# A change to a kernel

A Trainium2 kernel in raw Bass. Each change is traced through the code before it is run; then its result is given, and at the end why.

## The inputs

From the reference program:

~~~python
D_MODEL = 1024
BATCH = 1
SEQ = 256
DEPTH = 2
CHUNK = 64
GDN_HEADS = 8
GDN_DK = 128
GDN_DV = 128
GDN_CONV = 4
GDN_QK = GDN_HEADS * GDN_DK
GDN_V = GDN_HEADS * GDN_DV
GDN_IN = 2 * GDN_QK + 2 * GDN_V + 2 * GDN_HEADS
GDN_DT_MIN = 1e-3
GDN_DT_MAX = 1e-1
S5_GROUP = 16
S5_GROUPS = D_MODEL // S5_GROUP
S5_STATE = 64
S5_DT_MIN = 1e-3
S5_DT_MAX = 1e-1
D_FF = 11 * D_MODEL // 4
N_EXPERTS = 8
TOP_K = 2
D_FF_EXPERT = D_FF // 2
N_EVEN = (DEPTH + 1) // 2
N_ODD = DEPTH // 2
ALPHA = (2 * DEPTH) ** 0.25
BETA_INIT = (8 * DEPTH) ** -0.25
LN_EPS = 1e-5
NORM_EPS = 1e-6
DEPTH_2 = 1
PLE_DIM = 256
CONV_WIDTH = D_MODEL // 2
CONV_HEADS = 8
CONV_K = 3
SGU_WIDTH = D_MODEL // 2
SGU_HEADS = 8
SGU_HEAD_DIM = SGU_WIDTH // SGU_HEADS
CHUNK_2 = 128
MIX_WIDTH = CONV_WIDTH + SGU_WIDTH
IN_PROJ_WIDTH = 3 * CONV_WIDTH + 2 * SGU_WIDTH
N_GROUPS = 4
EXPERTS_PER_GROUP = 8
TOP_K_INNER = 2
D_EXPERT = D_MODEL // 2
EPS = 1e-6
_drawn_inputs = setup_inputs
def setup_inputs(seed=0):
    out = dict(first_inputs(seed))
    for name, value in second_inputs(seed + 1).items():
        if name != "x":
            out[name + "_2"] = value
    return out
def setup_inputs(seed=0):
    import zlib
    import numpy as np
    out = dict(_drawn_inputs(seed))
    spreads = {}
    factors = {'gdn_norm_g': 2.873,
     's5_lam_re': 8.0,
     's5_b_re': 3.083,
     's5_c_re': 3.142,
     'moe_b_router': 8.0,
     'g_sgu_2': 3.185,
     'b_group_2': 6.615,
     'b_router_2': 3.582,
     'g_ple_2': 7.891}
    for name, (base, spread) in spreads.items():
        noise = np.random.default_rng([zlib.crc32(name.encode()), seed]).standard_normal(out[name].shape)
        drawn = base * np.exp(spread * noise) if base else spread * noise
        out[name] = jnp.asarray(drawn.astype(out[name].dtype))
    for name, factor in factors.items():
        out[name] = (out[name] * factor).astype(out[name].dtype)
    return out
~~~

## The kernel

This version passes the check below. Parts that the changes do not touch are left out, as marked.

~~~python
from contextlib import ExitStack
from typing import NamedTuple
import numpy as np
import concourse.bass as bass
from concourse import mybir
F32 = mybir.dt.float32
F32R = mybir.dt.float32r
I32 = mybir.dt.int32
U32 = mybir.dt.uint32
ALU = mybir.AluOpType
ACT = mybir.ActivationFunctionType
AX = mybir.AxisListType
P = 128
SEQ, D = 256, 1024
HALVES, DC = SEQ // P, D // P
# ... lines 16 to 26 left out
EXPERTS, SLOTS1 = 8, 128
# ... lines 28 to 34 left out
UNIT = 4096
# ... lines 36 to 45 left out
        self.sem, self.n = sem, 0
# ... lines 47 to 50 left out
def program(nc, I, out, upto="all"):
    ctx = ExitStack()
    with ctx:
# ... lines 54 to 56 left out
        def sem(name):
            if name not in sems:
                sems[name] = ctx.enter_context(nc.semaphore(name))
            return sems[name]
# ... lines 61 to 65 left out
        (cum, negm, blk, first64, last64, before, ones, upto_t, blk32, half_mask, lvl4, lvl5,
# ... lines 67 to 71 left out
        psum = ctx.enter_context(nc.psum_tensor("psum", [P, 8, 512], F32))
        bank = [psum[:, i, :] for i in range(8)]
# ... lines 74 to 88 left out
        cs = Carver(small, 0, 56)
        stats = cs(HALVES, 2, 6)
        mv = cs(HALVES, 2)
        rstd = cs(HALVES, 1)
        rtmp = cs(HALVES, 1)
        g_cols = cs(3, DC)
        cs = Carver(front, 0, UNIT - 16 * P)
        w_ba = cs(DC, 16)
        conv_w = cs(QKV, TAPS)
        a_log, dt_bias = cs(HEADS), cs(HEADS)
        norm_g = cs(P)
        ba = cs(HALVES, 16)
        g_t, beta, sp_t, sp_a = (cs(HALVES, HEADS) for _ in range(4))
        rn = cs(HALVES, 2 * HEADS)
        gc, eg, kd_s, kb_s, kbg_s, rq_s = (cs(HALVES, HEADS) for _ in range(6))
        s_scale = cs(2 * HALVES, HEADS)
        oms, of = cs(HALVES, HEADS), cs(HALVES, HEADS)
        conv2_w = cs(CW // P, CONV2_TAPS)
        b_sp = cs(SGU_HEADS)
# ... lines 108 to 113 stand in the diff
        w_r2, b_r2 = cs(DC, GROUPS2 + EXPERTS2), cs(GROUPS2 + EXPERTS2)
        WORK, FFN_R_AT, K0_AT, SPLIT_AT, SPLIT = 30208, 20480, 26944, 9664, 4 * D + 4 * UNIT
        GX_AT = QKV * (2 * SEQ + TAPS - 1) + 2 * D
        GW_AT = GX_AT + D
        with nc.sbuf_tensor("sb_ring", [P, RING, UNIT], F32) as ring, \
                nc.sbuf_tensor("sb_xT", [P, DC, SEQ], F32) as xT, \
                nc.sbuf_tensor("sb_lnp", [P, 2, D], F32) as lnp, \
                nc.sbuf_tensor("sb_work", [P, WORK], F32) as work:
            pass
        ring_r = sb("ring_r", [P, RING, UNIT], F32R)
        xT_r = sb("xT_r", [P, DC, SEQ], F32R)
        lnp_r = sb("lnp_r", [P, 2, D], F32R)
        with nc.sbuf_tensor("sb_below_gw", [P, GW_AT], F32), \
                nc.sbuf_tensor("sb_gw_r", [P, 3, 2 * D], F32R) as gw_r:
            pass
# ... lines 129 to 138 left out
        hid_low = rounded("hid_low", FFN_R_AT + DC * SEQ, DC, SEQ)
        s5_x_low = hid_low
# ... lines 141 to 161 left out
        def bc(ap, axis, n):
            a = ap.unsqueeze(axis)
            shape = list(a.shape)
            shape[axis] = n
            return a.to_broadcast(shape)
# ... lines 167 to 170 left out
        x1_high = xT_r.rearrange("p k t -> p (k t)").rearrange("p (h d) -> p h d", h=HALVES)
# ... lines 172 to 183 left out
        def mm(o, lhsT, rhs, start=True, stop=True, **kw):
            return nc.tensor.matmul(o, lhsT, rhs, start=start, stop=stop, **kw)
        TSTAGE = {0: 0, 1: 1, 2: 2, 4: 3, 5: 4, 6: 5}
        D_S5IN, D_GLU, D_WIN2, D_WOUT2, D_PLE, D_END = 0, 8, 24, 44, 52, 60
        WOUT2_ORDER = ((0, 0), (0, 1), (1, 0), (1, 1), (0, 2), (0, 3), (1, 2), (1, 3))
        def dn_place(p):
            if p < D_GLU:
                return U_S5IN + p // 4, p % 4
            if p < D_WIN2:
                return U_GLU + (p - D_GLU) // 4, p % 4
# ... lines 194 to 199 left out
        def dn_columns(p):
            return p < D_GLU or D_WIN2 <= p < D_WIN2 + 12
        def dn_piece(tile, p):
            u, i = dn_place(p)
            if p < D_GLU:
# ... lines 205 to 207 left out
        def dn_buffer(p):
            t = s5_in_high if p < D_GLU else glu_high if p < D_WIN2 else mix_high if p < D_PLE else ple_high
            return t[:, p % 3, :].rearrange("p (k n) -> p k n", k=DC if dn_columns(p) else 2)
        def dn_high(act, p):
            if p < 3:
                act.wait_ge(sem(f"piece_loaded{p}"), 32)
            else:
                unit_ready(act, dn_place(p)[0])
            if p >= 3:
                act.wait_ge(sem("dense_used"), p - 2)
            act.activation(dn_buffer(p), dn_piece(ring, p), ACT.Copy).then_inc(sem("dense_high"), 1)
        def dn_low(v, p):
            v.wait_ge(sem("dense_high"), p + 1)
            v.tensor_tensor(dn_piece(ring_r, p), dn_piece(ring, p), dn_buffer(p).bitcast(F32), ALU.subtract)\
             .then_inc(sem("dense_low"), 1)
        def dn_columns_tensor(pe, p, o, xh, xlo):
            pe.wait_ge(sem("dense_low"), p + 1)
# ... lines 225 to 230 left out
        def dn_columns_high(pe, p, o, xh):
            pe.wait_ge(sem("dense_low"), p + 1)
# ... lines 233 to 239 left out
        def dn_rows_tensor(pe, p, o, xh, xlo):
            pe.wait_ge(sem("dense_low"), p + 1)
            i = dn_place(p)[1]
            wh_, wl_ = dn_buffer(p), dn_piece(ring_r, p)
            for h in range(HALVES):
                t = slice(h * P, (h + 1) * P)
                for k in range(2):
                    kk = 2 * i + k
                    mm(o[h], xh[:, kk, t], wh_[:, k, :], kk == 0, False)
                    mm(o[h], xlo[:, kk, t], wh_[:, k, :], False, False)
                    ins = mm(o[h], xh[:, kk, t], wl_[:, k, :], False, kk == DC - 1)
            ins.then_inc(sem("dense_used"), 1)
# ... lines 252 to 321 left out
        def turn_half_evacuate(eng, n, gain, dst, h):
            t = TSTAGE[n]
            for q in range(2):
# ... lines 325 to 329 left out
                else:
                    ins = eng.tensor_tensor(o, i, bc(gain[:, 4 * q:4 * q + 4], 2, P), ALU.mult)
# ... lines 332 to 343 left out
        S = cw(HEADS, P)
# ... lines 345 to 401 left out
        xT_flat = xT_r.rearrange("p k t -> p (k t)")
# ... lines 403 to 448 left out
        def gdn_tensor(pe):
# ... lines 450 to 488 left out
            for c, t in enumerate((first64, last64)):
                ins = mm(bank[3][:, 64 + 16 * c:80 + 16 * c], t, g_all)
            ins.then_inc(sem("gates_ps"), 1)
            for G in range(NGRP):
# ... lines 493 to 506 left out
                for i in range(HD):
                    for c, r in enumerate(CH):
                        kk = kT[:, h0 + i, h * P + CHUNK * c:h * P + CHUNK * (c + 1)]
                        mm(bank_own(4 + G % 2)[r, i, :], kk, kk)
                for i in range(HD):
                    for c, r in enumerate(CH):
# ... lines 513 to 563 left out
            for G in range(NGRP):
# ... lines 565 to 573 left out
                for i in range(HD):
                    j = HD * G + i
                    for c, r in enumerate(CH):
# ... lines 577 to 646 left out
        def gdn_scalar(act):
# ... lines 648 to 745 left out
            for h in range(HALVES):
                norm_root(act, 0, h)
                turn_half_evacuate(act, 0, None, xT_r, h)
        def gdn_vector(v):
# ... lines 750 to 772 left out
            dve_link(v, v.tensor_tensor(sp_t[:, :, :], ba[:, :, HEADS:], bc(dt_bias, 1, HALVES), ALU.add))
# ... lines 774 to 786 left out
            v.scalar_tensor_tensor(g_t[:, :, :], sp_t[:, :, :], -1.0, bc(a_log, 1, HALVES), ALU.mult, ALU.mult)\
             .then_inc(sem("gates_vector"), 1)
            v.wait_ge(sem("gates_vector"), 3)
            v.tensor_copy(gBo[:, :, :], bc(g_t.rearrange("p a b -> p (a b)"), 2, CHUNK)).then_inc(sem("gates_vector"), 1)
            v.wait_ge(sem("gates_act"), 4)
            dve_link(v, v.tensor_tensor(kb_s[:, :, :], rn[:, :, HEADS:], beta[:, :, :], ALU.mult))
            v.tensor_copy(kbBo[:, :, :], bc(kb_s.rearrange("p a b -> p (a b)"), 2, CHUNK)).then_inc(sem("gates_vector"), 1)
# ... lines 794 to 803 left out
            def masked(m, G):
# ... lines 805 to 808 left out
                v.tensor_tensor(grp(A_levels[m % 2], G), grp(LTo, G), bc(lvl[m], 1, HD), ALU.mult).then_inc(sem("a_done"), 1)
# ... lines 810 to 834 left out
            for m in range(6):
                for G in range(NGRP):
                    g = NGRP * m + G
                    idb = bc(ident_own, 1, HD)
# ... lines 839 to 874 left out
            for n in range(2 * HALVES):
# ... lines 876 to 884 left out
                for b in range(2):
# ... lines 886 to 888 left out
                    else:
                        v.wait_ge(sem("qs_ps"), 2 * (n - 1) + b + 1)
                        v.tensor_tensor(o_rows[rows, j, :], bank3(2 + b)[rows], bc(eg[rows, h, HD * b:HD * b + HD], 2, P),
# ... lines 892 to 928 left out
            def x_low(h):
                for q in range(2):
                    o = (slice(None), slice(4 * q, 4 * q + 4), slice(h * P, (h + 1) * P))
                    v.wait_ge(sem("xT_ready"), 2 * h + q + 1)
                    v.tensor_tensor(xl[o], bank3(2 * h + q), xT_r[o].bitcast(F32), ALU.subtract).then_inc(sem("xl_ready"), 1)
# ... lines 934 to 943 left out
        def gdn_gpsimd(g):
# ... lines 945 to 948 left out
            for h in range(HALVES):
                g.wait_ge(sem("z_done"), 4 + h + 1)
                z_h = zs[:, h, :].rearrange("p (e d) -> p e d", e=HEADS)
                g.tensor_tensor(z_h, z_h, bc(norm_g, 1, HEADS), ALU.mult).then_inc(sem("zg_done"), 1)
# ... lines 953 to 988 left out
        for b, nch in enumerate(FF_BLOCKS * 2):
# ... lines 990 to 1018 left out
        def ffn_tensor(pe):
            for s, (kind, b, c) in enumerate(FF_ORDER[:FF_LAST]):
# ... lines 1021 to 1034 left out
                else:
# ... lines 1036 to 1038 left out
                    for k in range(DC):
                        mm(o, wh_[:, k, :], xT_r[:, k, :], k == 0, False)
                        mm(o, wl_[:, k, :], xT_r[:, k, :], False, False)
# ... lines 1042 to 1058 left out
        def ffn_scalar(act):
            for s in range(FF_PIECES + 5):
# ... lines 1061 to 1082 left out
                for i, at_ in enumerate((26, 29, 33, 37)):
# ... lines 1084 to 1098 left out
            for p in range(3):
                dn_high(act, D_S5IN + p)
            norm_scalar(act, 1)
            turn_evacuate(act, 1, None, xT_r)
# ... lines 1103 to 1108 left out
        def ffn_vector(v):
# ... lines 1110 to 1125 left out
            for p in range(2):
                dn_low(v, D_S5IN + p)
# ... lines 1128 to 1134 left out
            for h in range(HALVES):
                for q in range(2):
                    o = (slice(None), slice(4 * q, 4 * q + 4), slice(h * P, (h + 1) * P))
                    v.wait_ge(sem("xT_ready"), 4 + 2 * h + q + 1)
                    v.tensor_tensor(s5_x_low[o], bank3(2 * h + q), xT_r[o].bitcast(F32), ALU.subtract)\
                     .then_inc(sem("xl_ready"), 1)
            dn_low(v, D_S5IN + 2)
# ... lines 1142 to 1145 left out
        def s5_prepare(v, s):
# ... lines 1147 to 1150 left out
            def st1(t):
                return bc(t[:, st], 2, 32)
# ... lines 1153 to 1220 left out
            for i, at_ in enumerate((25, 29, 33)):
# ... lines 1222 to 1258 left out
            def turn(m, lo, hi, part, first=0, n=PAIRS):
                i, a, o = slice(first, first + n), slice(lo, hi), slice(m + lo, m + hi)
                tmp = work[:, s5_tmp_at:s5_tmp_at + n * (hi - lo)].rearrange("p (a m) -> p a m", a=n)
                p_r, p_i = bc(pw_r[:, i], 2, hi - lo), bc(pw_i[:, i], 2, hi - lo)
                if part == 0:
                    half_product(v, cosT[:, i, o], cosT[:, i, a], p_r, sinT[:, i, a], p_i, tmp, ALU.subtract)
                else:
                    half_product(v, sinT[:, i, o], cosT[:, i, a], p_i, sinT[:, i, a], p_r, tmp, ALU.add)
            for at_, m in ((27, 2), (31, 4), (35, 8)):
                if s == at_:
                    square()
                    turn(m, 0, m, 0)
                if s == at_ + 1:
                    turn(m, 0, m, 1)
            if s == 37:
                square()
            if s in (38, 39):
                turn(16, 0, 16, s - 38)
            if s == 40:
                square()
# ... lines 1279 to 1284 stand in the diff
        k_own = [ft(D).rearrange("p (z c) -> p z c", z=DC)] + [lnp[:, i, :].rearrange("p (z c) -> p z c", z=DC) for i in range(2)]
        d_diag = spare[:, 3 * D:4 * D].rearrange("p (z c) -> p z c", z=DC)
        dec_rows = [early[:, i:i + PQ, :].rearrange("p a (b t) -> p (a b) t", t=NSTEP) for i in (0, 10)]
        GLU_AT = 26112
        glu_s = work[:, GLU_AT:GLU_AT + D].rearrange("p (h n) -> p h n", h=HALVES)
        glu_t = work[:, GLU_AT + D:GLU_AT + D + 512]
        sums_T = work[:, SPLIT_AT:SPLIT_AT + DC * SEQ].rearrange("p (k t) -> p k t", k=DC)
        centred = work[:, XN_AT:XN_AT + 2 * D].rearrange("p (h d) -> p h d", h=HALVES)
        def s5_in():
            return psum[:, 2:2 + PQ, 0:2 * NSTEP].rearrange("p i (r t) -> p i r t", r=2)
        y_all = work[:, y_at:y_at + STEP * 2 * D].rearrange("p (n r a c) -> p n r a c", n=STEP, r=2, a=PAIRS)
        own_all = psum[:, 6:8, 0:DC // 2 * (STEP - 1) * 32].rearrange("p b (q n c) -> p b q n c", q=DC // 2, n=STEP - 1)
        def own_step(pe):
            for q in range(DC):
                for part, b in enumerate((bbar_r, bbar_i)):
                    for i in range(PQ):
                        ins = mm(own_all[32 * i:32 * i + 32, q // 4, q % 4, :, :], b[:, PQ * q + i, :],
                                 y_all[:, 0:STEP - 1, part, PQ * q + i, :], part == 0, part == 1, skip_group_check=True)
            ins.then_inc(sem("k0_ps"), 1)
        def s5_tensor(pe):
            def projected(c):
                if c >= 2:
                    pe.wait_ge(sem("s5_u_done"), c - 1)
                dn_columns_tensor(pe, D_S5IN + c, bank[c % 2][:, 0:SEQ], xT_r, s5_x_low)
            def driven(q):
                pe.wait_ge(sem("s5_u_done"), q + 1)
                if q >= 1:
                    pe.wait_ge(sem("s5_pre"), q)
                for ri in range(2):
                    for s in range(STEP):
                        for i in range(PQ):
                            r = slice(32 * i, 32 * i + 32)
                            ins = mm(s5_in()[:, i, ri, :],
                                     bt[r, q, 2 * s + ri, :], uT[r, q, s::STEP], s == 0, s == STEP - 1)
                ins.then_inc(sem("s5_in_ps"), 1)
            def read_out(z):
                if z == 0:
                    pe.wait_ge(sem("k0_done"), PQ * (STEP - 1))
                    pe.wait_ge(sem("s5_pool"), 5)
                if z >= 2:
                    pe.wait_ge(sem("s5_gelu"), 2 * (z - 1))
                yb = bank[6 + z % 2][:, 0:SEQ].rearrange("p (n s) -> p n s", s=STEP)
                u = uT[:, z, :].rearrange("p (n s) -> p n s", s=STEP)
                mm(yb[:, :, STEP - 1], d_diag[:, z, :], u[:, :, STEP - 1], True, False, skip_group_check=True)
                for n in range(STEP - 1):
                    mm(yb[:, :, n:STEP - 1], k_own[n][:, z, :], u[:, :, 0:STEP - 1 - n], False, False, skip_group_check=True)
                pe.wait_ge(sem("s5_post"), z + 1)
                for part, y in enumerate((y_re, y_im)):
                    hh = rotb[z % 2][:, 4 + part, :, :]
                    for i in range(PQ):
                        mm(yb[32 * i:32 * i + 32, :, STEP - 1], y[0][:, PQ * z + i, :], hh[:, i, :], False, part == 1,
                           skip_group_check=True)
                    for n in range(STEP - 1):
                        for i in range(PQ):
                            ins = mm(yb[32 * i:32 * i + 32, 1:, n], y[n + 1][:, PQ * z + i, :], hh[:, i, 0:NSTEP - 1], False, part == 1,
                                     skip_group_check=True)
                ins.then_inc(sem("s5_y_ps"), 1)
            pe.wait_ge(sem("xl_ready"), 4 + 1)
            dn_columns_high(pe, D_S5IN, bank[0][:, 0:SEQ], xT_r)
            pe.wait_ge(sem("xl_ready"), 8)
            dn_columns_rest(pe, D_S5IN, bank[0][:, 0:SEQ], s5_x_low)
            for q in range(3):
                projected(2 * q + 1)
                driven(q)
                projected(2 * q + 2)
            projected(DC - 1)
# ... lines 1351 to 1362 stand in the diff
                    ins = pe.transpose(bank[2 * q + h][:, c * P:(c + 1) * P],
                                       xres[:, h, 512 * q + c * P:512 * q + (c + 1) * P], ident)
                ins.then_inc(sem("turned"), 1)
            def logits(h, q):
                pe.wait_ge(sem("xT_ready"), 4 * TSTAGE[2] + 2 * q + h + 1)
                for k in range(4 * q, 4 * q + 4):
                    ins = mm(bank[h][:, 0:EXPERTS], sums_T[:, k, h * P:(h + 1) * P], w_ln[:, 0, k, :], k == 0, k == DC - 1)
                if q == 1:
                    ins.then_inc(sem("logits_ps"), 1)
            def last_rows(h):
                t = slice(h * P, (h + 1) * P)
                for i in range(1, 4):
                    p = D_GLU + 12 + i
                    if h == 0:
                        pe.wait_ge(sem("dense_low"), p + 1)
                    wh_, wl_ = dn_buffer(p), dn_piece(ring_r, p)
                    for k in range(2):
                        kk = 2 * i + k
                        mm(bank[6 + h][:, :], xT_r[:, kk, t], wh_[:, k, :], False, False)
# ... lines 1382 to 1393 stand in the diff
            last_rows(1)
            turned(0, 1)
            logits(0, 0)
            logits(1, 0)
            logits(0, 1)
            turned(1, 1)
            logits(1, 1)
            awake(6, 4)
        def s5_scalar(act):
            act.wait_ge(sem("xl_ready"), 8)
            def decay_row(z):
                if z >= 2:
                    act.wait_ge(sem("s5_scan"), z - 1)
                for r in range(2):
                    act.activation(dec_rows[z % 2][:, PQ * r:PQ * (r + 1), 1:], bc(decay4[:, PQ * z:PQ * (z + 1)], 2, NSTEP - 1),
                                   ACT.Copy).then_inc(sem("dec_ready"), 1)
            def own_blocks(n):
                for i in range(PQ):
                    r = slice(32 * i, 32 * i + 32)
                    act.activation(k_own[n][r, :, r].rearrange("p (b q) c -> p b q c", b=2), own_all[r, :, :, n, :], ACT.Copy)\
                       .then_inc(sem("k0_done"), 1)
            for c in range(DC):
                if c in (1, 2):
                    decay_row(c - 1)
                if c == 3:
                    act.wait_ge(sem("k0_ps"), 1)
                    act.wait_ge(sem("s5_pool"), 4)
                if c >= 3 and c - 3 < STEP - 1:
                    own_blocks(c - 3)
                if c + 3 < DC:
                    dn_high(act, D_S5IN + c + 3)
# ... lines 1425 to 1437 stand in the diff
            load_norm(act, 2)
            for p in range(D_GLU + 3, D_GLU + 8):
                dn_high(act, p)
            def gate(j, h):
                act.wait_ge(sem("dense_used"), D_GLU + (8, 14 + 2 * h)[j])
                if j > 0:
                    act.wait_ge(sem("glu_done"), h + 1)
                act.activation(glu_s[:, h, :], bank[4 * j + 2 + h][:, :], ACT.Sigmoid).then_inc(sem("glu_sig"), 1)
            def evacuated(h, q):
                act.wait_ge(sem("turned"), 4 * TSTAGE[2] + 2 * q + h + 1)
                act.activation(sums_T[:, 4 * q:4 * q + 4, h * P:(h + 1) * P], bank3(2 * q + h), ACT.Copy).then_inc(sem("xT_ready"), 1)
            for p in range(D_GLU + 8, D_GLU + 11):
                dn_high(act, p)
            gate(0, 0)
            gate(0, 1)
            for p in range(D_GLU + 11, D_WIN2):
                dn_high(act, p)
# ... lines 1455 to 1458 left out
            gate(1, 1)
            evacuated(0, 1)
            norm_root(act, 2, 0)
            evacuated(1, 1)
            norm_root(act, 2, 1)
            split_high(act, 0, 1)
        def s5_gpsimd(g):
            for t in dec_rows:
                g.memset(t[:, :, 0:1], 0.0).then_inc(sem("s5_pool"), 1)
            g.wait_ge(sem("k0_ps"), 1)
            g.memset(k_own[0], 0.0).then_inc(sem("s5_pool"), 1)
            g.wait_ge(sem("rows_normed"), rows_at(1) + 4)
            g.memset(lnp[:, :, :], 0.0).then_inc(sem("s5_pool"), 1)
            for z in range(DC):
                g.tensor_scalar(d_diag[:, z, :], ident, s5_d[:, z:z + 1], None, ALU.mult).then_inc(sem("d_made"), 1)
# ... lines 1474 to 1479 stand in the diff
            def turned_in(q):
                B = rotb[q % 2]
                drive = s5_in().rearrange("p i r t -> p r i t")
                v.wait_ge(sem("s5_in_ps"), q + 1)
                if q >= 2:
                    v.wait_ge(sem("s5_out"), q - 1)
                v.tensor_tensor(B[:, 0:2], drive, turning(cosT, q), ALU.mult)
                v.tensor_tensor(B[:, 2:4], drive, turning(sinT, q), ALU.mult).then_inc(sem("s5_pre"), 1)
            def summed(z):
                B = rotb[z % 2]
                v.wait_ge(sem("s5_pre"), z + 1)
                v.tensor_tensor(B[:, 0], B[:, 0], B[:, 3], ALU.add)
                v.tensor_tensor(B[:, 1], B[:, 1], B[:, 2], ALU.subtract).then_inc(sem("s5_turned"), 1)
            def scanned(z):
                B = rotb[z % 2]
                v.wait_ge(sem("s5_turned"), z + 1)
                v.wait_ge(sem("s5_pool"), 2)
                v.wait_ge(sem("dec_ready"), 2 * (z + 1))
                v.tensor_tensor_scan(B[:, 2:4].rearrange("p r i t -> p (r i t)"), dec_rows[z % 2].rearrange("p a t -> p (a t)"),
                                     B[:, 0:2].rearrange("p r i t -> p (r i t)"), 0.0, ALU.mult, ALU.add).then_inc(sem("s5_scan"), 1)
            def turned_out(z):
                B = rotb[z % 2]
                v.wait_ge(sem("s5_scan"), z + 1)
                if z >= 2:
                    v.wait_ge(sem("s5_y_ps"), z - 1)
                v.tensor_tensor(B[:, 4:6], B[:, 2:4], turning(cosT, z), ALU.mult)
                v.tensor_tensor(B[:, 6:8], B[:, 2:4], turning(sinT, z), ALU.mult).then_inc(sem("s5_out"), 1)
            def out_summed(z):
                B = rotb[z % 2]
                v.wait_ge(sem("s5_out"), z + 1)
# ... lines 1510 to 1519 stand in the diff
                for c in (2 * q + 4, 2 * q + 5):
                    if c < DC:
                        dn_low(v, D_S5IN + c)
                if q >= 2:
                    out_summed(q - 2)
                if 1 <= q <= DC:
                    summed(q - 1)
                if q >= 4:
                    hid_split(v, q - 4)
# ... lines 1529 to 1541 stand in the diff
                v.tensor_tensor(glu_t, glu_s[:, h, :], bank[4 * j + h][:, :], ALU.mult).then_inc(sem("glu_done"), 1)
                v.wait_ge(sem("glu_done"), 2 * j + h + 1)
                xs = xres[:, h, 512 * j:512 * j + 512]
                v.scalar_tensor_tensor(xs, xs, ALPHA, glu_t, ALU.mult, ALU.add).then_inc(sem("glu_summed"), 1)
            def moments(j, h):
                v.wait_ge(sem("glu_summed"), 2 * j + h + 1)
                ins = v.bn_stats(stats[:, h, j, :], xres[:, h, 512 * j:512 * j + 512])
                if j == 1:
                    row_moments(v, 2, h, ins)
            for h in range(HALVES):
                summed(0, h)
                moments(0, h)
                for p in ((D_GLU + 11, D_GLU + 12), (D_GLU + 13, D_GLU + 14, D_GLU + 15))[h]:
                    dn_low(v, p)
            split_low(v, 0, 0)
# ... lines 1557 to 1574 left out
        def hid_split(v, z):
            v.wait_ge(sem("s5_gelu"), 2 * z + 2)
            v.tensor_tensor(hid_low[:, z, :], s5_hid[:, z, :], xT_r[:, z, :].bitcast(F32), ALU.subtract)\
             .then_inc(sem("hid_split"), 1)
# ... lines 1579 to 1601 left out
        mask1, comb1 = ew(HALVES, EXPERTS), ew(HALVES, EXPERTS)
        rank1 = ew(EXPERTS + 1, HALVES)
        gate1 = ew(EXPERTS + 1, HALVES)
# ... lines 1605 to 1608 left out
        def rank_tensor(pe, n, mask, ne):
            pe.wait_ge(sem("mask_ready"), 2 * n + 1)
            mm(bank[0][:, 0:ne], before, mask[:, 0, :])
            mm(bank[0][:, ne:2 * ne], ones, mask[:, 0, :], True, False)
            mm(bank[0][:, ne:2 * ne], before, mask[:, 1, :], False, True)
            mm(bank[1][:, 0:ne], ones, mask[:, 0, :], True, False)
            mm(bank[1][:, 0:ne], ones, mask[:, 1, :], False, True).then_inc(sem("rank_ps"), 1)
# ... lines 1616 to 1654 left out
        LAST_EXPERT = EXPERTS - 1
        def m1_pe_names(e):
# ... lines 1657 to 1659 left out
            if e == EXPERTS:
# ... lines 1661 to 1665 left out
        def m1_act_names(e):
# ... lines 1667 to 1669 left out
            if e == EXPERTS:
# ... lines 1671 to 1673 left out
        def m1_dve_names(e):
# ... lines 1675 to 1677 left out
            if e == EXPERTS:
# ... lines 1679 to 1682 left out
        def m1_counts(names_of):
            table, n = {}, 0
            for e in range(-1, EXPERTS + 1):
# ... lines 1686 to 1715 left out
        def moe1_tensor(pe):
            rank_tensor(pe, 0, mask1, EXPERTS)
# ... lines 1718 to 1726 left out
            def combine(last=False):
                for i in (0, 2, 1, 3) if last else range(4):
                    if last:
                        pe.wait_ge(dved, M1_DVE[EXPERTS, f"ol{i % 2}"])
# ... lines 1731 to 1793 left out
            for e in range(EXPERTS):
# ... lines 1795 to 1849 left out
        def moe1_scalar(act):
# ... lines 1851 to 1858 left out
            def outputs(e):
                if e < EXPERTS:
                    act.wait_ge(ped, M1_PE[e - 1, "d2b"])
                for i in range(2):
                    if e == EXPERTS:
# ... lines 1864 to 1887 left out
            for e in range(EXPERTS):
# ... lines 1889 to 1918 left out
            outputs(EXPERTS)
# ... lines 1920 to 1929 left out
        def moe1_vector(v):
# ... lines 1931 to 1937 left out
            for h in range(HALVES):
                v.wait_ge(sem("logits_ps"), h + 1)
                ins = v.scalar_tensor_tensor(lg[:, h, 0:EXPERTS], sums_ln[:, 0, :], mv[:, h, 0:1], bank[h][:, 0:EXPERTS], ALU.mult, ALU.add)
            dve_link(v, ins)
            for h in range(HALVES):
                v.wait_ge(sem("rstd_ready"), 2 * 2 + h + 1)
                ins = v.scalar_tensor_tensor(lgE[:, h, :], lg[:, h, 0:EXPERTS], rstd[:, h, :], sums_ln[:, 1, :], ALU.mult, ALU.add)
# ... lines 1945 to 1953 left out
            rank_vector(v, 0, EXPERTS, mask1)
            dve_link(v, v.tensor_scalar(rank1[:, 0:EXPERTS, :].rearrange("p e h -> p h e"), mask1[:, :, :], 1.0, None, ALU.subtract))
# ... lines 1956 to 1972 left out
            def combined(e, *parts):
                for i in parts:
# ... lines 1975 to 1992 left out
            def weighted():
# ... lines 1994 to 1997 left out
                v.tensor_copy(gate1[:, 0:EXPERTS, :].rearrange("p e h -> p h e"), comb1[:, :, :]).then_inc(sem("mask_ready"), 1)
                flags_vector(v, EXPERTS, ((0, SLOTS1),))
# ... lines 2000 to 2007 left out
            for e in range(EXPERTS):
# ... lines 2009 to 2041 left out
            outputs(EXPERTS)
            combined(EXPERTS, 0, 2, 1, 3)
            v.wait_ge(step, M1_DVE[EXPERTS, "c3"])
# ... lines 2045 to 2273 left out
        def moe2_vector(v):
# ... lines 2275 to 2287 left out
            dve_link(v, v.tensor_tensor(ohG[:, :, :], bc(iota[:, 0:GROUPS2], 1, HALVES),
# ... lines 2289 to 2355 left out
        OVER_EXPERTS = (EXPERTS, EXPERTS2, EXPERTS2)
# ... lines 2357 to 2367 left out
        def overflow_sync(sp, n):
            with sp.If(over_flag(sp, n) == 1):
                loaded = sem(f"over_loaded{n}")
                if n == 0:
                    with sp.Fori(0, EXPERTS) as it:
# ... lines 2373 to 2396 left out
        def overflow_body_tensor(pe, n):
            nb, x = len(OVER_BLOCKS[n]), OVER_X[n]
            step = sem(f"over_step{n}")
            with pe.Fori(0, OVER_EXPERTS[n]) as it:
# ... lines 2401 to 2409 left out
                for b, nch in enumerate(OVER_BLOCKS[n]):
# ... lines 2411 to 2436 left out
        def overflow_scalar(act, n):
            nb = len(OVER_BLOCKS[n])
            step = sem(f"over_step{n}")
            with act.If(over_flag(act, n) == 1):
                with act.Fori(0, OVER_EXPERTS[n]) as it:
# ... lines 2442 to 2449 left out
                    for b, nch in enumerate(OVER_BLOCKS[n]):
# ... lines 2451 to 2459 left out
        def overflow_vector(v, n, flag=None):
# ... lines 2461 to 2463 left out
            with v.If((over_flag(v, n) if flag is None else flag) == 1):
                v.tensor_scalar(iota_over, iota, float(OVER_FIRST[n] + 1), None, ALU.add).then_inc(step, 1)
                with v.Fori(0, OVER_EXPERTS[n]) as it:
# ... lines 2467 to 2473 left out
                    for b, nch in enumerate(OVER_BLOCKS[n]):
# ... lines 2475 to 2510 left out
        def x2_round(act, n):
            t = TSTAGE[n]
            for h in range(HALVES):
                for q in range(2):
                    o = (slice(None), slice(4 * q, 4 * q + 4), slice(h * P, (h + 1) * P))
                    act.wait_ge(sem("xT_ready"), 4 * t + 2 * h + q + 1)
                    act.activation(xT_r[o], x2_whole[o], ACT.Copy).then_inc(sem("x_rounded"), 1)
        def x2_split(v, n, *halves):
            m = 0 if n == 4 else 1
            for h in halves or range(HALVES):
                for q in range(2):
                    o = (slice(None), slice(4 * q, 4 * q + 4), slice(h * P, (h + 1) * P))
                    v.wait_ge(sem("x_rounded"), 10 * m + 2 * h + q + 1)
                    v.tensor_tensor(x2_low[o], x2_whole[o], xT_r[o].bitcast(F32), ALU.subtract).then_inc(sem("x_split"), 1)
        def mix2_tensor(pe):
            pe.wait_ge(sem("x_split"), 4)
            dn_columns_rest(pe, D_WIN2, bank[0][:, 0:SEQ], x2_low)
            for j in range(3):
                for c in range(1 if j == 0 else 0, NC2):
                    dn_columns_tensor(pe, D_WIN2 + NC2 * j + c, bank[2 * j + c // 2][:, SEQ * (c % 2):SEQ * (c % 2) + SEQ],
                                      xT_r, x2_low)
                if j == 0:
                    pe.wait_ge(sem("mix2_operand"), HALVES)
                    for h in range(HALVES):
                        ins = mm(bank[6][:, h * P:(h + 1) * P], ones, r_diag[:, h, :])
                    ins.then_inc(sem("side_ps"), 1)
            for j in range(2):
# ... lines 2538 to 2542 left out
                for i in range(4):
                    dn_rows_tensor(pe, D_WIN2 + 12 + 4 * j + i, o, xT_r, x2_low)
# ... lines 2545 to 2560 left out
            for p, (j, i) in enumerate(WOUT2_ORDER):
# ... lines 2562 to 2568 left out
                if p < 6:
                    dn_rows_tensor(pe, D_WOUT2 + p, (bank[4 + 2 * j][:, :], bank[5 + 2 * j][:, :]), y2_high, y2_low)
            def last_rows(h):
                t = slice(h * P, (h + 1) * P)
                for p in (6, 7):
                    if h == 0:
                        pe.wait_ge(sem("dense_low"), D_WOUT2 + p + 1)
# ... lines 2576 to 2610 left out
        def mix2_scalar(act):
            mix2_loads(act)
            for c in range(NC2):
                dn_high(act, D_WIN2 + 3 + c)
# ... lines 2615 to 2618 left out
            for p in range(D_WIN2 + 7, D_WIN2 + 17):
                dn_high(act, p)
# ... lines 2621 to 2623 left out
            dn_high(act, D_WIN2 + 17)
            dn_high(act, D_WIN2 + 18)
            for j in range(2):
# ... lines 2627 to 2630 left out
                if j == 0:
                    for p in (D_WIN2 + 19, D_WOUT2, D_WOUT2 + 1):
                        dn_high(act, p)
# ... lines 2634 to 2636 left out
            for p in range(D_WOUT2 + 2, D_WOUT2 + 6):
                dn_high(act, p)
# ... lines 2639 to 2641 left out
            for p in range(D_WOUT2 + 6, D_PLE):
                dn_high(act, p)
            norm_scalar(act, 5)
        def mix2_vector(v):
            for h in range(HALVES):
                row_sums(v, 4, xres, h)
            dn_low(v, D_WIN2 + 3)
# ... lines 2649 to 2653 left out
            v.tensor_tensor(wsT[:, :, :], wsT[:, :, :], bc(upto_t, 1, SGU_HEADS), ALU.mult).then_inc(sem("mix2_operand"), 1)
            for p in range(D_WIN2 + 4, D_WIN2 + 8):
                dn_low(v, p)
# ... lines 2657 to 2660 left out
            for c in range(NC2):
                dn_low(v, D_WIN2 + 8 + c)
# ... lines 2663 to 2669 left out
            for c in range(NC2):
                dn_low(v, D_WIN2 + 12 + c)
# ... lines 2672 to 2679 left out
            dn_low(v, D_WIN2 + 16)
# ... lines 2681 to 2683 left out
            for p in (D_WIN2 + 17, D_WIN2 + 18, D_WIN2 + 19, D_WOUT2, D_WOUT2 + 1):
                dn_low(v, p)
# ... lines 2686 to 2695 left out
            dn_low(v, D_WOUT2 + 2)
            for h in range(HALVES):
                v.wait_ge(sem("mixed_ps"), h + 1)
                o = vg[:, h, :].rearrange("p (e d) -> p e d", e=SGU_HEADS)
                dve_link(v, v.tensor_tensor(o, bank[2 + h][:, :].rearrange("p (e d) -> p e d", e=SGU_HEADS), bc(b_sp, 2, SD), ALU.add))
                v.tensor_tensor(vg[:, h, :], vg[:, h, :], ug[:, h, :], ALU.mult).then_inc(sem("ysgu_done"), 1)
            for p in range(D_WOUT2 + 3, D_WOUT2 + 6):
                dn_low(v, p)
# ... lines 2704 to 2707 left out
            for p in range(D_WOUT2 + 6, D_PLE):
                dn_low(v, p)
# ... lines 2710 to 2716 left out
            def evacuated(h, q):
                v.wait_ge(sem("turned"), 4 * TSTAGE[5] + 2 * q + h + 1)
                v.tensor_tensor(xT[:, 4 * q:4 * q + 4, h * P:(h + 1) * P], bank3(4 + 2 * q + h),
                                bc(g_cols[:, 1, 4 * q:4 * q + 4], 2, P), ALU.mult).then_inc(sem("xT_ready"), 1)
# ... lines 2721 to 2754 left out
        def sums_evacuate(v):
            for m, i in enumerate(QUARTERS):
                v.wait_ge(sem("turned"), 4 * TSTAGE[6] + m + 1)
                v.tensor_tensor(quarter(ple_whole, i), combine_bank(i).rearrange("p (c t) -> p c t", c=4),
                                bc(g_cols[:, 2, 4 * (i % 2):4 * (i % 2) + 4], 2, P), ALU.mult).then_inc(sem("xT_ready"), 1)
        def sums_round(act):
            for m, i in enumerate(QUARTERS):
                act.wait_ge(sem("xT_ready"), 4 * TSTAGE[6] + m + 1)
                act.activation(quarter(xT_r, i), quarter(ple_whole, i), ACT.Copy).then_inc(sem("x_rounded"), 1)
        def sums_split(v):
            for m, i in enumerate(QUARTERS):
                v.wait_ge(sem("x_rounded"), 10 + m + 1)
                v.tensor_tensor(quarter(ple_low, i), quarter(ple_whole, i), quarter(xT_r, i).bitcast(F32), ALU.subtract)\
                 .then_inc(sem("x_split"), 1)
        def ple_tensor(pe):
            pe.wait_ge(sem("x_split"), 14)
            for p in range(5):
                j = p // 4
                dn_rows_tensor(pe, D_PLE + p, (bank[4 + 2 * j][:, :], bank[5 + 2 * j][:, :]), xT_r, ple_low)
            for h in range(HALVES):
                t = slice(h * P, (h + 1) * P)
                for i in range(1, 4):
                    p = D_PLE + 4 + i
                    if h == 0:
                        pe.wait_ge(sem("dense_low"), p + 1)
                    wh_, wl_ = dn_buffer(p), dn_piece(ring_r, p)
                    for k in range(2):
                        kk = 2 * i + k
                        mm(bank[6 + h][:, :], xT_r[:, kk, t], wh_[:, k, :], False, False)
                        mm(bank[6 + h][:, :], ple_low[:, kk, t], wh_[:, k, :], False, False)
                        ins = mm(bank[6 + h][:, :], xT_r[:, kk, t], wl_[:, k, :], False, kk == DC - 1)
                ins.then_inc(sem("dense_used"), 1)
        PLE_MULS = (1, 3, 5, 6)
        def ple_scalar(act):
            late_loads(act)
            dn_high(act, D_PLE + 3)
# ... lines 2791 to 2798 left out
            for p in range(D_PLE + 4, D_END - 1):
                dn_high(act, p)
            gate(0)
            gate(1)
            dn_high(act, D_END - 1)
# ... lines 2804 to 2816 left out
        def ple_vector(v):
            v.wait_ge(sem("dense_low"), D_PLE + 2)
            dn_low(v, D_PLE + 2)
            for h in range(HALVES):
                row_sums(v, 6, xres, h)
            for p in range(D_PLE + 3, D_END - 1):
                dn_low(v, p)
            v.wait_ge(sem("side_kept"), 2 + 4)
            for i in range(4):
                j, h = i // 2, i % 2
                if i == 1:
                    dn_low(v, D_END - 1)
# ... lines 2829 to 2844 left out
        LAST = {"gdn": 1, "ffn": 2, "s5": 3, "moe1": 4, "mix2": 5, "moe2": 6, "all": 7}[upto]
        STORES = 2 * HALVES if LAST == 7 else HALVES
        block = ctx.enter_context(nc.Block())
        @block.sync
        def _(sp):
# ... lines 2850 to 2854 left out
            def released(u):
# ... lines 2856 to 2868 left out
                elif u < U_MOE1:
                    sp.wait_ge(sem("dense_used"), D_GLU + 4 * (u - U_GLU + 1))
# ... lines 2871 to 2890 left out
            for name, dst in (("w_r1", w_r1), ("b_r1", b_r1), ("w_r2", w_r2), ("b_r2", b_r2), ("ln_cols", ln_cols)):
                sp.dma_start(dst, I[name]).then_inc(sem("router_loaded"), 16)
# ... lines 2893 to 2897 left out
            if LAST >= 2:
# ... lines 2899 to 2910 left out
            if LAST >= 3:
# ... lines 2912 to 2922 left out
            if LAST >= 4:
# ... lines 2924 to 2932 left out
                for e in range(EXPERTS):
# ... lines 2934 to 2943 left out
            if LAST >= 5:
# ... lines 2945 to 2949 left out
            if LAST >= 6:
# ... lines 2951 to 2969 left out
            if LAST >= 7:
# ... lines 2971 to 2974 left out
            nst = {1: 0, 2: 1, 3: 2, 4: 4, 5: 5, 6: 6, 7: 7}[LAST]
            src = xn if LAST == 7 else xres
            if LAST == 7:
                for h in range(HALVES):
                    sp.wait_ge(sem("ple_sig"), 5 + h)
                    sp.dma_start(out[h, :, 0:512], xn[:, h, 0:512]).then_inc(sem("stored"), 16)
                for h in range(HALVES):
                    sp.wait_ge(sem("rows_normed"), rows_at(7) + h + 1)
                    sp.dma_start(out[h, :, 512:], xn[:, h, 512:]).then_inc(sem("stored"), 16)
            for h in range(HALVES if LAST < 7 else 0):
                sp.wait_ge(sem("rows_normed"), rows_at(nst) + 2 * h + 2)
                sp.dma_start(out[h], src[:, h, :]).then_inc(sem("stored"), 16)
            sp.wait_ge(sem("stored"), 16 * STORES)
        @block.tensor
        def _(pe):
            gdn_tensor(pe)
            turn_tensor(pe, 0, xres)
            phase_end(pe, 1)
            awake(8, 4)
# ... lines 2994 to 2999 stand in the diff
                turn_half(pe, 1, xres, 1)
                pe.wait_ge(sem("xT_ready"), 4 * (TSTAGE[1] + 1))
            if LAST >= 3:
                s5_tensor(pe)
            if LAST >= 4:
                moe1_tensor(pe)
                overflow_tensor(pe, 0)
                awake(24, 0)
                turn_half(pe, 4, xres, 0)
                turn_half(pe, 4, xres, 1)
                pe.wait_ge(sem("xT_ready"), 4 * (TSTAGE[4] + 1) - 2)
                awake(6, 0)
                pe.wait_ge(sem("x_rounded"), 4)
                dn_columns_high(pe, D_WIN2, bank[0][:, 0:SEQ], xT_r)
                phase_end(pe, 4)
            if LAST >= 5:
                mix2_tensor(pe)
            if LAST >= 6:
                moe2_tensor(pe)
                sums_tensor(pe)
            if LAST >= 7:
                ple_tensor(pe)
        @block.scalar
        def _(act):
            gdn_scalar(act)
            phase_end(act, 1)
            if LAST >= 2:
                ffn_scalar(act)
            if LAST >= 3:
                s5_scalar(act)
            if LAST >= 4:
                moe1_scalar(act)
                overflow_scalar(act, 0)
                for p in range(D_WIN2, D_WIN2 + 3):
                    dn_high(act, p)
# ... lines 3035 to 3037 left out
            if LAST >= 5:
                mix2_scalar(act)
            if LAST >= 6:
                moe2_scalar(act)
                overflow_scalar(act, 1)
                for p in range(D_PLE, D_PLE + 2):
                    dn_high(act, p)
                sums_round(act)
                dn_high(act, D_PLE + 2)
            if LAST >= 7:
                ple_scalar(act)
        @block.vector
        def _(v):
            gdn_vector(v)
            phase_end(v, 1)
            if LAST >= 2:
                ffn_vector(v)
            if LAST >= 3:
                s5_vector(v)
            if LAST >= 4:
# ... lines 3058 to 3060 left out
                    row_sums(v, 3, xres, h)
                for h in range(HALVES):
                    norm_half(v, 3, xres, xres, h)
                turn_evacuate(v, 4, g_cols[:, 0, :], x2_whole)
                x2_split(v, 4)
                phase_end(v, 4)
            if LAST >= 5:
                mix2_vector(v)
            if LAST >= 6:
                overflow_vector(v, 1, moe2_vector(v))
                sums_evacuate(v)
                sums_split(v)
            if LAST >= 7:
                ple_vector(v)
        @block.gpsimd
# ... lines 3076 to 3081 stand in the diff
                for p in range(D_WIN2, D_WIN2 + 3):
                    dn_low(g, p)
                phase_end(g, 4)
            if LAST >= 6:
                for p in range(D_PLE, D_PLE + 2):
                    dn_low(g, p)
            if LAST >= 7:
                ple_gpsimd(g)
def kernel(**inputs):
    import concourse.bacc as _bacc
    from concourse.bass_utils import run_bass_kernel_spmd as _run
    arrays = layouts(inputs)
    nc = _bacc.Bacc("TRN2", target_bir_lowering=False, num_devices=1, dynamic_dma_scratch_size=512)
    I = {name: nc.dram_tensor(name, a.shape, F32, kind="ExternalInput").ap() for name, a in arrays.items()}
    out = nc.dram_tensor("out", (HALVES, P, D), F32, kind="ExternalOutput").ap()
# ... lines 3097 to 3117 left out
def layouts(inp):
# ... lines 3119 to 3137 left out
    A["ln_cols"] = np.stack([chunkcols(inp[n][1, 0]) for n in ("ln_g", "ln_b")], axis=1)
# ... lines 3139 to 3160 left out
    A["w_r1"], A["b_r1"] = kchunks(inp["moe_w_router"][0]), rep(inp["moe_b_router"][0])
# ... lines 3162 to 3192 left out
    exps = [blocks(inp["moe_w1"][0, e], inp["moe_w3"][0, e], inp["moe_w2"][0, e]) for e in range(EXPERTS)]
# ... lines 3194 to 3201 left out
~~~

## The check

Each version is built for the chip and then run in the instruction-level simulator with its race detector on. The run must end, and the outputs must be finite and agree with the reference within bounds. A version can fail by a data race, a semaphore race, a deadlock, NaN or inf, wrong values, a read of memory that it has not written, or a refusal by the build. The simulator fills memory that was never written with NaN and refuses most reads of bytes that still belong to an earlier tile.

## Change 1, to the kernel above

~~~diff
--- before.py
+++ after.py
@@ -108,6 +108,7 @@
         s5_d = cs(DC)
         ln_cols = cs(2, DC)
         w_ln = cs(2, DC, EXPERTS)
+        w_ln_sum = cs(2, 4, EXPERTS)
         sums_ln = cs(2, EXPERTS)
         idx_u = sb("idx_u", [P, HALVES, 8], U32)
         w_r1, b_r1 = cs(DC, EXPERTS), cs(EXPERTS)
@@ -1279,6 +1280,22 @@
             for i in range(4):
                 if s == 41 + i:
                     turn(32, 16 * (i // 2), 16 * (i // 2) + 16, i % 2)
+        def router_sums_gpsimd(g):
+            g.wait_ge(sem("router_loaded"), 80)
+            for m in range(2):
+                g.tensor_tensor(w_ln[:, m, :, :], w_r1, bc(ln_cols[:, m, :], 2, EXPERTS), ALU.mult).then_inc(sem("ln_scaled"), 1)
+            for i, n in enumerate((4, 2, 1)):
+                g.wait_ge(sem("ln_scaled"), 2 + i)
+                parts = (w_ln, w_ln_sum)[i > 0]
+                g.tensor_tensor(w_ln_sum[:, :, 0:n, :], parts[:, :, 0:n, :], parts[:, :, n:2 * n, :], ALU.add).then_inc(sem("ln_scaled"), 1)
+        def router_sums_tensor(pe):
+            pe.wait_ge(sem("ln_scaled"), 5)
+            mm(bank[4][:, 512 - 2 * EXPERTS:512].rearrange("p (m e) -> p m e", m=2), ones, w_ln_sum[:, :, 0, :]).then_inc(sem("k0_ps"), 1)
+        def router_sums_vector(v):
+            ps = bank[4][:, 512 - 2 * EXPERTS:512].rearrange("p (m e) -> p m e", m=2)
+            v.wait_ge(sem("k0_ps"), 2)
+            v.tensor_scalar(sums_ln[:, 0, :], ps[:, 0, :], -1.0, None, ALU.mult)
+            v.tensor_tensor(sums_ln[:, 1, :], ps[:, 1, :], b_r1, ALU.add).then_inc(sem("ln_scaled"), 1)
         ft = Carver(work, s5_tmp_at, WORK)
         PQ = PAIRS // DC
         rotb = [ft(8, PQ, NSTEP) for _ in range(2)]
@@ -1351,12 +1368,15 @@
             for q in range(3, DC):
                 driven(q)
                 read_out(q - 3)
-            pe.wait_ge(sem("ln_scaled"), 1)
-            for m in range(2):
-                for k in range(DC):
-                    mm(bank[0][:, EXPERTS * m:EXPERTS * (m + 1)], ones, w_ln[:, m, k, :], k == 0, k == DC - 1)
-            for z in range(DC - 3, DC):
-                read_out(z)
+            def glu_rows(j, i):
+                pe.wait_ge(sem("hid_split"), 2 * i + 2)
+                dn_rows_tensor(pe, D_GLU + 4 * j + i, (bank[2 * j][:, :], bank[2 * j + 1][:, :]), xT_r, hid_low)
+            read_out(DC - 3)
+            read_out(DC - 2)
+            pe.wait_ge(sem("ln_scaled"), 6)
+            glu_rows(0, 0)
+            glu_rows(0, 1)
+            read_out(DC - 1)
             def turned(h, q):
                 pe.wait_ge(sem("glu_summed"), 2 * q + h + 1)
                 for c in range(4):
@@ -1382,12 +1402,9 @@
                         mm(bank[6 + h][:, :], hid_low[:, kk, t], wh_[:, k, :], False, False)
                         ins = mm(bank[6 + h][:, :], xT_r[:, kk, t], wl_[:, k, :], False, kk == DC - 1)
                 ins.then_inc(sem("dense_used"), 1 + h)
-            pe.wait_ge(sem("s5_gelu"), 2 * DC)
-            pe.wait_ge(sem("ln_scaled"), 2)
             for j in range(4):
-                for i in range(4 if j < 3 else 1):
-                    pe.wait_ge(sem("hid_split"), 2 * i + 2)
-                    dn_rows_tensor(pe, D_GLU + 4 * j + i, (bank[2 * j][:, :], bank[2 * j + 1][:, :]), xT_r, hid_low)
+                for i in range(2 if j == 0 else 0, 4 if j < 3 else 1):
+                    glu_rows(j, i)
             last_rows(0)
             turned(0, 0)
             turned(1, 0)
@@ -1425,13 +1442,15 @@
                 act.wait_ge(sem("dense_used"), D_S5IN + c + 1)
                 act.activation(uT[:, c, :], bank[c % 2][:, 0:SEQ], ACT.Copy).then_inc(sem("s5_u_done"), 1)
             for q in range(DC):
+                if q == DC - 2:
+                    act.wait_ge(sem("s5_in_ps"), DC)
+                    for i in range(2):
+                        dn_high(act, D_GLU + i)
                 if q == DC - 1:
-                    act.wait_ge(sem("s5_in_ps"), DC)
-                    for i in range(3):
-                        dn_high(act, D_GLU + i)
-                act.wait_ge(sem("s5_y_ps"), q + 1)
+                    dn_high(act, D_GLU + 2)
                 if q + 2 < DC:
                     decay_row(q + 2)
+                act.wait_ge(sem("s5_y_ps"), q + 1)
                 y = bank[6 + q % 2][:, 0:SEQ]
                 act.activation(xT_r[:, q, :], y, ACT.Gelu).then_inc(sem("s5_gelu"), 1)
                 act.activation(s5_hid[:, q, :], y, ACT.Gelu).then_inc(sem("s5_gelu"), 1)
@@ -1474,6 +1493,8 @@
             g.wait_ge(sem("d_made"), DC)
             g.wait_ge(sem("k0_done"), PQ)
             g.tensor_tensor(k_own[0], k_own[0], d_diag, ALU.add).then_inc(sem("s5_pool"), 1)
+            dn_low(g, D_GLU)
+            dn_low(g, D_GLU + 1)
         def s5_vector(v):
             def turning(t, q):
                 return bc(t[:, PQ * q:PQ * (q + 1), :], 1, 2)
@@ -1510,10 +1531,7 @@
                 v.tensor_tensor(B[:, 4], B[:, 4], B[:, 7], ALU.subtract)
                 v.tensor_tensor(B[:, 5], B[:, 5], B[:, 6], ALU.add).then_inc(sem("s5_post"), 1)
             dn_low(v, D_S5IN + 3)
-            v.wait_ge(sem("router_loaded"), 80)
-            for m in range(2):
-                ins = v.tensor_tensor(w_ln[:, m, :, :], w_r1, bc(ln_cols[:, m, :], 2, EXPERTS), ALU.mult)
-            ins.then_inc(sem("ln_scaled"), 1)
+            router_sums_vector(v)
             for q in range(DC + 2):
                 if q < DC:
                     turned_in(q)
@@ -1529,13 +1547,11 @@
                 if 1 <= q <= DC:
                     scanned(q - 1)
                     turned_out(q - 1)
+            v.wait_ge(sem("dense_low"), D_GLU + 2)
+            dn_low(v, D_GLU + 2)
             hid_split(v, DC - 2)
-            dn_low(v, D_GLU)
-            v.tensor_scalar(sums_ln[:, 0, :], bank[0][:, 0:EXPERTS], -1.0, None, ALU.mult)
-            v.tensor_tensor(sums_ln[:, 1, :], bank[0][:, EXPERTS:2 * EXPERTS], b_r1, ALU.add).then_inc(sem("ln_scaled"), 1)
-            dn_low(v, D_GLU + 1)
             hid_split(v, DC - 1)
-            for p in range(D_GLU + 2, D_GLU + 11):
+            for p in range(D_GLU + 3, D_GLU + 11):
                 dn_low(v, p)
             def summed(j, h):
                 v.wait_ge(sem("glu_sig"), 2 * j + h + 1)
@@ -2994,6 +3010,7 @@
             if LAST >= 2:
                 ffn_tensor(pe)
                 own_step(pe)
+                router_sums_tensor(pe)
                 awake(16, 4)
                 turn_half(pe, 1, xres, 0)
                 awake(6, 4)
@@ -3076,6 +3093,8 @@
         def _(g):
             gdn_gpsimd(g)
             phase_end(g, 1)
+            if LAST >= 2:
+                router_sums_gpsimd(g)
             if LAST >= 3:
                 s5_gpsimd(g)
             if LAST >= 4:
~~~

### Trace

1. Hunks in order.
 - `w_ln_sum = cs(2, 4, EXPERTS)`: 64 more columns in the `front` carve.
 - `router_sums_gpsimd/tensor/vector`: `w_ln`, `w_ln_sum`, `sums_ln`, bank 4 columns 496 to 511, semaphores `ln_scaled` (up to 6) and `k0_ps` (up to 2).
 - `s5_tensor`: the bank 0 sums are removed, `glu_rows(0,0)` and `(0,1)` (banks 0, 1) go before the last `read_out`, and the waits on `s5_gelu` 16 and `ln_scaled` 2 go.
 - `s5_scalar`: `dn_high` of pieces 8 and 9 moves to q = 6, piece 10 stays at q = 7, and `decay_row` goes before the `s5_y_ps` wait.
 - `s5_gpsimd`: `dn_low` of pieces 8 and 9.
 - `s5_vector`: `router_sums_vector`, a wait on `dense_low` 10, then `dn_low` of piece 10.
 - Blocks: the new calls on PE and GpSimd.

2. Space. The printed carve sums to about 1304 columns with the new 64, with `GROUPS2 + EXPERTS2` = 36. The limit is `UNIT - 16 * P` = 2048, so it fits.

3. GpSimd sums. Two multiplies take `ln_scaled` to 2. For i = 0 the wait is 2, and `w_ln[:, :, 0:4]` plus `4:8` gives 3. For i = 1 the wait is 3, and columns `0:2` plus `2:4` of `w_ln_sum` give 4. For i = 2 the wait is 4, and `0:1` plus `1:2` give 5. Each read follows a wait on its producer, which the Trainium skill's GPSIMD page asks for only across cores. The in-place adds are elementwise at the same index. All operands are SBUF, and index 0 then holds the sum of all eight chunks.

4. Do `w_r1`, `ln_cols` and `b_r1` arrive first? Five DMAs raise `router_loaded` to 80, and GpSimd waits for the full 80. The vector's read of `b_r1` follows through `ln_scaled` 5, PE and `k0_ps` 2. The chain is complete.

5. PE matmul. `ones` against `w_ln_sum[:, :, 0, :]` yields 2 x 8 columns, matching the 496 to 511 view. It follows `own_step` on PE, so `k0_ps` becomes 1 and then 2 in order. Scalar and GpSimd wait for 1, and the vector waits for 2. No other increment can meet the vector's wait.

6. Can `awake(16, 4)` or `awake(6, 4)` spoil columns 496 to 511? Its body is left out, so its columns are unseen. Clearing written-bits does not clear data, and the result is complete in one matmul. That `awake` already wrote bank 4 right after `own_step` shows no earlier reader of bank 4 is exposed by the new write.

7. Can the vector's bank 4 read meet the `awake` matmuls? The vector reads after `dn_low(v, D_S5IN + 3)`, which waits for `dense_high` 4. Scalar's `dn_high(3)` waits for `dense_used` 1, raised by the first S5 piece, after both `awake` calls. Matmuls complete in order, so those are finished.

8. Can it meet `driven(0)`? `s5_in()` is banks 2 to 5; three `k_own` blocks suggest `STEP` 4, so columns 0 to 127. `driven(0)` waits only for `s5_u_done` 1, from Scalar, and comes after `projected(1)`, which needs `dense_low` 2. Neither requires the vector to have passed `router_sums_vector`. So PE may write bank 4 while the vector reads columns 496 to 511 of it. The bytes are disjoint, but the skill's PSUM page makes two engines in one bank and quadrant a collision whatever the columns.
 How near is it? Call the rise of `dense_used` to 1 time T. Scalar's piece copy takes about 1 us and the vector's 1024-element subtraction about 1.2 us, so the two small reads fall near T + 2.3 to 2.8 us. PE begins `projected(1)` at T. If its left-out body is three products over eight chunks, it is 24 matmuls of 256 columns, at least 2.6 us before weight loads. The read probably precedes, by a small margin, but no semaphore enforces it. `driven(1)` is ordered, since `s5_pre` 1 follows on the vector queue.

9. `dense_low` with two producers. The vector's pieces 4 to 7 end at loop q = 1. GpSimd's piece 8 waits for `dense_high` 9. Scalar issues that after `s5_in_ps` 8, hence after `projected(7)`, which waited for `dense_low` 8. GpSimd then gives 9 and 10, and the vector waits for 10 before raising 11. Increments stay totally ordered.

10. Early buffers. `dn_high` of pieces 8 to 10 still follows `s5_in_ps` 8 and `dense_used` 6 to 8. The placement of `glu_high` is left out; the explicit guard is unchanged.

11. `decay_row(q + 2)` waits for `s5_scan` q + 1 before `s5_y_ps` q + 1. Does that cycle? Scan q sits in vector iteration q + 1. It needs `driven(q + 1)`, which comes after `read_out(q - 3)` and so needs gelu only up to q - 5, and it stands behind `hid_split(v, q - 3)`, which needs gelu up to q - 3. For q = 5 the drive is the sixth, before `read_out(3)`. No cycle. The scan wait still protects `dec_rows[z % 2]`.

12. The tail. Scalar at q = 6 needs `s5_in_ps` 8, met once `driven(7)` has run. PE runs `read_out(5)` and `read_out(6)`, then waits for `ln_scaled` 6, set early by the vector. `glu_rows(0,0)` waits for `hid_split` 2 and `dense_low` 9; `(0,1)` for 4 and 10. GpSimd depends only on Scalar's highs, issued before `s5_y_ps` 7. `read_out(7)` needs gelu 5 and `s5_post` 8, both reached in the vector loop before its new wait for `dense_low` 10. No loop of waits forms.

13. Removed waits. Banks 0 and 1 for j = 0 were last read by Scalar's `uT` copies, and `driven(7)` waited for `s5_u_done` 8. For j = 1 to 3, PE has passed `hid_split` 8, whose last split waits for `s5_gelu` 16, so banks 6 and 7 are read out. Banks 2 to 5 were read by `turned_in(7)`, ordered through `s5_post` 8.

14. Operand readiness. `glu_rows(0,0)` reads chunks 0 and 1, and `(0,1)` chunks 2 and 3, of `xT_r` and `hid_low`; Scalar meanwhile writes chunk 6. The group open in banks 0 and 1 is untouched by `read_out(7)` in bank 7. The arithmetic is the same sum in another order.

15. Weighing. The only open fault is step 8, possible rather than certain: disjoint columns, a very short read, and a probable but unenforced gap. Everything else closes. The riskiest new access is the vector's read of bank 4; the wait on `k0_ps` 2 closes its data dependence, and `dn_low(v, D_S5IN + 3)` closes it against `awake`, though not against `driven(0)`. A pass is forecast narrowly, with a bank conflict the main alternative.

Verdict before the run: it passes the check (chance of passing: 57 in 100).

### Result

The version failed with a data race.

~~~text
PsumBankConflict: PSUM bank conflict (core 0): PE WRITE(psum) and the earlier DVE READ(psum) both use PSUM bank 4, partitions 0-31, and nothing orders them: the earlier instruction is DVE instruction #655 and engine PE is only synchronized with DVE instructions through #651.
Prior Instruction I-13759 : DVE TensorTensor out=[dt.float32@sb_front_set+900:[[4096, 128], [1, 8]]] in=[dt.float32@psum_set+2552:[[4096, 128], [1, 8]], dt.float32@sb_front_set+972:[[4096, 128], [1, 8]]] op=AluOpType.add  update:S[ln_scaled]++1
Current Instruction I-4266 :  PE Matmult out=[dt.float32@psum_set+2048:[[4096, 128], [1, 64]]] in=[dt.float32@sb_work_set+1953792:[[30208, 32], [4, 64]], dt.float32@sb_work_set+1933312:[[30208, 32], [1, 128]]] start_tensor_calc=True stop_tensor_calc=False tile_size=(32, 128) tile_position=(64, 0) 
~~~

## Trying a fix

Step 8 found it. DVE #655 is the `ps[:, 1, :]` read at element 2552, bank 4 column 504; PE I-4266 is `driven(0)` with i = 2, writing at 2048. PE is synchronized only through #651, so it needs `ln_scaled` 6 before `driven(0)`.

~~~diff
--- before.py
+++ after.py
@@ -1326,4 +1326,6 @@
             def driven(q):
                 pe.wait_ge(sem("s5_u_done"), q + 1)
+                if q == 0:
+                    pe.wait_ge(sem("ln_scaled"), 6)
                 if q >= 1:
                     pe.wait_ge(sem("s5_pre"), q)
@@ -1374,5 +1376,4 @@
             read_out(DC - 3)
             read_out(DC - 2)
-            pe.wait_ge(sem("ln_scaled"), 6)
             glu_rows(0, 0)
             glu_rows(0, 1)
~~~

`ln_scaled` 6 rises when the vector's second bank 4 read completes, so every `driven` write follows both reads. The earlier wait closes no cycle: the vector needs `k0_ps` 2 and `dense_high` 4, which rests on `dense_used` 1, and PE has supplied both before `projected(1)`. No space or count changes. The remaining risk is a later fault that the stop hid, for instance in the early dense buffers, whose placement is left out. Chance of passing: 82 in 100.

The patched version passed the check.

The run confirms that `ln_scaled` 6, taken in `driven` at `q == 0`, orders PE behind both bank 4 reads, and that no later fault was hidden. That PE raises `dense_used` to 1 before `projected(1)` rests on the left-out body of `dn_columns_rest`; the run ended, which agrees with it. The patched version was not run on a chip. The patch cures the fault. Dropping the late wait loses nothing, since PE has already passed the same count. Given up is only the freedom of `driven(0)` to start before the vector's two reads. No part of the change is lost.

## Why change 1 failed

The rule comes from the Trainium skill's PSUM page: two engines in one bank and 32-partition quadrant must be ordered, even at disjoint columns.

A chip is exposed too: overlapping accesses raise `PSUM_COLLISION`, with reads mostly wrong. Whether they overlap in time was not run.

In the first kernel the sums lay in bank 0, read after the drives, and `pe.wait_ge(sem("ln_scaled"), 2)` held PE before the GLU rows.

The trace in hindsight. Step 8 found the pair and the rule, and stated "no semaphore enforces it". It also estimated times, "The read probably precedes, by a small margin", and step 15 turned that into "possible rather than certain" and a pass. The assumption was that a favourable gap could satisfy a check that reports two accesses when "nothing orders them". The message counts synchronization, not nanoseconds.

Step 12 met the `ln_scaled` 6 wait and noted only that it is "set early by the vector", without asking which bank accesses precede it on PE.

Step 11 calls the drive for q = 5 the sixth; it is `driven(6)`, the seventh, though still before `read_out(3)`. Step 6's claim that `awake` wrote bank 4 and exposes no earlier reader rests on a body left out. The same step left the columns of `awake` unseen, so whether it overwrites columns 496 to 511 stayed open, step 10 left the placement of `glu_high` unseen, and step 15's "Everything else closes" was not earned by the reading. The patched version passed with those lines unchanged, so no second fault showed.

To carry over. When a PSUM result is moved into a bank that a later phase writes, find a semaphore wait on the writing engine, before its first write there, that covers, directly or through a chain of waits, the last read by another engine in the same 32-partition quadrants; disjoint columns and an estimated time gap do not count.
